# A change to a kernel

A Trainium2 kernel in Tile for eight cores. Each change is traced through the code before it is run; then its result is given, and at the end why.

## The inputs

From the reference program:

~~~python
D_MODEL = 2048
BATCH = 1
SEQ = 512
DEPTH = 1
D_MIX = D_MODEL
MLSTM_WIDTH = D_MIX // 2
MLSTM_HEADS = 4
MLSTM_HEAD_DIM = MLSTM_WIDTH // MLSTM_HEADS
MLSTM_CHUNK = 128
CONV_WIDTH = 4
S5_WIDTH = D_MIX - MLSTM_WIDTH
S5_GROUP = 16
S5_GROUPS = S5_WIDTH // S5_GROUP
S5_STATE = 64
S5_DT_MIN = 1e-3
S5_DT_MAX = 1e-1
PEER_HEADS = 8
PEER_NKEYS = 128
PEER_EXPERTS = PEER_NKEYS * PEER_NKEYS
PEER_TOPK = 16
PEER_QDIM = 256
PEER_BLOCK = 128
RMS_EPS = 1e-6
N_IN = 4 * MLSTM_WIDTH + 2 * MLSTM_HEADS + S5_WIDTH
kernel_name = 'hybrid_mlstm_s5_peer_block'
_drawn_inputs = setup_float32
def setup_float32(seed: int = 0) -> dict:
    key = jax.random.key(0)
    ks = jax.random.split(key, 24)
    f32 = jnp.float32
    nrm = lambda k, shape, s: jax.random.normal(k, shape, f32) * s
    L = DEPTH
    G, P, Hg = S5_GROUPS, S5_STATE, S5_GROUP
    f_bias = jnp.broadcast_to(jnp.linspace(3.0, 6.0, MLSTM_HEADS, dtype=f32), (L, MLSTM_HEADS))
    b_gates = jnp.concatenate([nrm(ks[3], (L, MLSTM_HEADS), 0.1),
                               f_bias + nrm(ks[4], (L, MLSTM_HEADS), 0.1)], axis=-1)
    lam_im0 = jnp.pi * jnp.arange(P, dtype=f32)
    log_dt = jax.random.uniform(ks[8], (L, G), f32, math.log(S5_DT_MIN), math.log(S5_DT_MAX))
    return dict(
        x=nrm(ks[0], (BATCH, SEQ, D_MODEL), 1.0),
        norm1_g=1.0 + nrm(ks[1], (L, D_MODEL), 0.1),
        w_in=nrm(ks[2], (L, D_MODEL, N_IN), D_MODEL ** -0.5),
        b_gates=b_gates,
        conv_qk_w=nrm(ks[5], (L, CONV_WIDTH, 2 * MLSTM_WIDTH), CONV_WIDTH ** -0.5),
        mlstm_norm_g=1.0 + nrm(ks[6], (L, MLSTM_WIDTH), 0.1),
        s5_lambda_re=-0.5 + nrm(ks[7], (L, G, P), 0.01),
        s5_lambda_im=lam_im0 + nrm(ks[9], (L, G, P), 0.01),
        s5_log_dt=log_dt,
        s5_b_re=nrm(ks[10], (L, G, P, Hg), (2 * Hg) ** -0.5),
        s5_b_im=nrm(ks[11], (L, G, P, Hg), (2 * Hg) ** -0.5),
        s5_c_re=nrm(ks[12], (L, G, Hg, P), P ** -0.5),
        s5_c_im=nrm(ks[13], (L, G, Hg, P), P ** -0.5),
        s5_d=nrm(ks[14], (L, G, Hg), 0.5),
        s5_glu_w=nrm(ks[15], (L, G, Hg, 2 * Hg), Hg ** -0.5),
        w_out=nrm(ks[16], (L, D_MIX, D_MODEL), D_MIX ** -0.5),
        norm2_g=1.0 + nrm(ks[17], (L, D_MODEL), 0.1),
        peer_wq=nrm(ks[18], (L, D_MODEL, PEER_HEADS * PEER_QDIM), D_MODEL ** -0.5),
        peer_subkeys=nrm(ks[19], (L, 2, PEER_NKEYS, PEER_QDIM // 2), (PEER_QDIM // 2) ** -0.5),
        peer_u=nrm(ks[20], (L, PEER_EXPERTS, D_MODEL), D_MODEL ** -0.5),
        peer_v=nrm(ks[21], (L, PEER_EXPERTS, D_MODEL), PEER_HEADS ** -0.5),
        final_g=1.0 + nrm(ks[22], (D_MODEL,), 0.1),
    )
def setup_float32(seed=0):
    import zlib
    import numpy as np
    out = dict(_drawn_inputs(seed))
    spreads = {}
    factors = {'s5_lambda_re': 200.0,
     's5_lambda_im': 29.312,
     's5_log_dt': 29.368,
     's5_b_re': 33.16,
     's5_b_im': 35.112,
     's5_c_re': 33.656,
     's5_c_im': 34.808}
    for name, (base, spread) in spreads.items():
        noise = np.random.default_rng([zlib.crc32(name.encode()), seed]).standard_normal(out[name].shape)
        drawn = base * np.exp(spread * noise) if base else spread * noise
        out[name] = __import__('jax').numpy.asarray(drawn.astype(out[name].dtype))
    for name, factor in factors.items():
        out[name] = (out[name] * factor).astype(out[name].dtype)
    return out
def setup_inputs():
    return {k: jnp.asarray(v).astype(jnp.bfloat16) for k, v in setup_float32(0).items()}
~~~

## The kernel

This version passes the check below. Parts that the changes do not touch are left out, as marked.

~~~python
import math
from contextlib import ExitStack
import concourse.bass as bass
from concourse import mybir
from concourse.masks import make_identity
ACT = mybir.ActivationFunctionType
ALU = mybir.AluOpType
AX = mybir.AxisListType
BF = mybir.dt.bfloat16
F32 = mybir.dt.float32
U32 = mybir.dt.uint32
GRP = [list(range(8))]
SH = ("core_a", "core_b", "hbm")
EPS = 1e-6
# ... lines 15 to 32 left out
def kernel(tc, ins, outs):
    nc = tc.nc
    v, s, g, pe = nc.vector, nc.scalar, nc.gpsimd, nc.tensor
    def dbg(name, ap):
        if DBG is not None and name in DBG:
            t = nc.dram_tensor("dbg_" + name, list(ap.shape), ap.dtype)
            nc.gpsimd.dma_start(out=t[tuple(slice(None) for _ in ap.shape)], in_=ap)
    def mm(out, lhsT, rhs, start, stop):
        pe.matmul(out, lhsT=lhsT, rhs=rhs, start=start, stop=stop, skip_group_check=True)
    def tt(out, a, b, op, e=None):
        (e or v).tensor_tensor(out=out, in0=a, in1=b, op=op)
    def ts(out, a, s1, op0, s2=None, op1=None, e=None):
        if op1 is None:
            (e or v).tensor_scalar(out=out, in0=a, scalar1=s1, scalar2=None, op0=op0)
        else:
            (e or v).tensor_scalar(out=out, in0=a, scalar1=s1, scalar2=s2, op0=op0, op1=op1)
    def stt(out, a, sc, b, op0, op1):
        v.scalar_tensor_tensor(out=out, in0=a, scalar=sc, in1=b, op0=op0, op1=op1)
    def act(out, in_, f, bias=0.0, scale=1.0, accum=None):
        if accum is None:
            s.activation(out=out, in_=in_, func=f, bias=bias, scale=scale)
        else:
            s.activation(out=out, in_=in_, func=f, bias=bias, scale=scale, accum_out=accum)
# ... lines 56 to 61 left out
    pv_ = ins["peer_v"][0]
    with tc.sbuf_pool(name="pa", bufs=1) as A, tc.psum_pool(name="psa", bufs=4) as PA, tc.psum_pool(
        name="psb", bufs=2
    ) as PB, tc.psum_pool(name="psc", bufs=2) as PC, nc.allow_non_contiguous_dma(reason="small parameter loads"), ExitStack() as tc_w:
        def ps(name="mm", dt=F32, shape=(128, 512)):
            return PA.tile(list(shape), dt, name=name, tag="mm")
        def psm(name="sm", dt=F32, shape=(128, 512)):
            return PB.tile(list(shape), dt, name=name, tag="sm")
        def psc(name="ac", dt=F32, shape=(128, 512)):
            return PC.tile(list(shape), dt, name=name, tag="ac")
# ... lines 72 to 74 left out
        idf = A.tile([128, 128], F32, name="idf")
        ones = A.tile([128, 128], BF, name="ones")
        onef = A.tile([128, 1], F32, name="onef")
        epst = A.tile([128, 1], F32, name="epst")
        ee = A.tile([128, 1], F32, name="ee")
        mh = A.tile([128, 1], F32, name="mh")
        lq = A.tile([128, 1], F32, name="lq")
        xTs = A.tile([128, 2, 512], BF, name="xTs")
        skT = A.tile([128, 256], BF, name="skT")
        g2o = A.tile([128, 2], BF, name="g2o")
        g2f = A.tile([128, 2], F32, name="g2f")
        fgt = A.tile([128, 256], BF, name="fgt")
        mine = A.tile([128, 2, 512], BF, name="mine")
        iot = A.tile([128, 128], BF, name="iot")
        iot16 = A.tile([128, 16], F32, name="iot16")
        zm = A.tile([128, 16], F32, name="zm")
# ... lines 91 to 99 stand in the diff
                    out=wi[:, :, dst:dst + n], in_=w_in[:, bass.ds(col, n) if not isinstance(col, int) else slice(col, col + n)].rearrange("(k p) n -> p k n", p=128))
            make_identity(nc, idb[:])
            make_identity(nc, idf[:])
            g.memset(ones[:], 1.0)
            g.memset(onef[:], 1.0)
            g.memset(epst[:], EPS)
            g.memset(lq[:], -math.log(16.0))
# ... lines 107 to 133 left out
            glw = B.tile([128, 2, 16], BF, name="glw")
# ... lines 135 to 154 left out
            def sm(name, shape, dt=F32, **k):
                return B.tile([128] + list(shape), dt, name=name, **k)
            with tc.manual_schedule(engines={mybir.EngineType.PE}):
# ... lines 158 to 250 left out
                vv = sm("vv", [4, 2, 128], BF)
                gt = sm("gt", [2, 4])
                pss = psc("pss", F32, (128, 4))
                pvs = [ps("pv", F32, (128, 264)) for _ in range(4)]
                for k in range(16):
                    sq = B.tile([128, 512], BF, name="sq", tag="sq", bufs=4)
# ... lines 257 to 283 left out
                qk = sm("qk", [4, 512], BF)
                def qk_mm(c):
                    col = (KC if c < 2 else QC) + (c % 2) * 128
                    pq = ps("pq")
                    for k in range(16):
                        mm(pq[:], wi[:, k, col:col + 128], xn[:, k], k == 0, k == 15)
                    return pq
                def qk_proj(c, pq=None):
                    pq = pq or qk_mm(c)
                    cj = c + 2 if c < 2 else c - 2
                    zp = B.tile([128, 515], F32, name="zp", tag="zp", bufs=2)
                    g.memset(zp[:, 0:3], 0.0)
                    tt(zp[:, 3:515], pq[:], rs[:], ALU.mult)
                    ac = B.tile([128, 512], F32, name="ac_", tag="ac", bufs=2)
                    act(ac[:], zp[:, 3:515], ACT.Copy, scale=cw[:, cj, 3:4])
                    for d in (2, 1, 0):
                        if c == 1:
                            cz = sm("cz", [512], tag="wd", bufs=2)
                            act(cz[:], zp[:, d:d + 512], ACT.Copy, scale=cw[:, cj, d:d + 1])
                            tt(ac[:], ac[:], cz[:], ALU.add, g)
                        else:
                            stt(ac[:], zp[:, d:d + 512], cw[:, cj, d:d + 1], ac[:], ALU.mult, ALU.add)
                    act(qk[:, c], ac[:], ACT.Silu)
                pq0 = qk_mm(0)
                prc = psm("prc")
                for i in range(4):
                    mm(prc[:, 128 * i:128 * i + 128], rc[:, i:i + 1].to_broadcast([128, 128]), idf[:], True, True)
                rs = sm("rs", [512])
# ... lines 312 to 317 stand in the diff
                ts(pin[:, 1:2], pin[:, 0:1], 4, ALU.logical_shift_right)
                ts(pin[:, 1:2], pin[:, 1:2], 1, ALU.bitwise_and)
                v.tensor_copy(out=par[:, 1:2], in_=pin[:, 1:2])
                ts(par[:, 0:1], par[:, 1:2], -1.0, ALU.mult, 1.0, ALU.add)
                CT = sm("CT", [2, 4, 16])
                for r in range(2):
                    cp = sm("cp", [2, 64], BF, tag="cp", bufs=2)
# ... lines 325 to 332 left out
                ts(CTn[:], CT[:, 1], -1.0, ALU.mult)
                yab = []
                for r in range(2):
                    ya, yb = sm("ya", [9, 4, 16], tag="xa", bufs=2), sm("yb", [9, 4, 16], tag="xb", bufs=2)
# ... lines 337 to 365 stand in the diff
                U4v = U4[:].rearrange("p j (c l) -> p l j c", l=8)
                Wt = sm("Wt", [2, 8, 128], BF)
                for r in range(2):
                    pw_ = psm("pwt", BF, (128, 8, 128))
                    for m in range(8):
                        pe.transpose(pw_[:, m], X[:, r, m].rearrange("q j a c -> q (j a c)"), idb[:])
                    if r:
# ... lines 373 to 401 stand in the diff
                    px = psm("px", F32, (128, 4, 64))
# ... lines 403 to 424 stand in the diff
                tt(rb[:], xin[:, 1], T[:, 1], ALU.mult, g)
                tt(R[:, 0], ra[:], rb[:], ALU.add)
                ra, rb = sm("ra", [4, 64], tag="ra", bufs=3), sm("rb", [4, 64], tag="ra", bufs=3)
                tt(ra[:], xin[:, 1], T[:, 0], ALU.mult)
                tt(rb[:], xin[:, 0], T[:, 1], ALU.mult, g)
                tt(R[:, 1], ra[:], rb[:], ALU.subtract)
                S = sm("S", [2, 4, 64], tag="xs", bufs=2)
# ... lines 432 to 436 left out
                ra, rb = sm("ra", [4, 64], tag="ra", bufs=3), sm("rb", [4, 64], tag="ra", bufs=3)
                tt(ra[:], S[:, 0], T[:, 0], ALU.mult)
                tt(rb[:], S[:, 1], T[:, 1], ALU.mult, g)
                tt(Sb[:, 0, :, 1:65], ra[:], rb[:], ALU.subtract)
                ra, rb = sm("ra", [4, 64], tag="ra", bufs=3), sm("rb", [4, 64], tag="ra", bufs=3)
# ... lines 442 to 447 stand in the diff
                so = sm("so", [512], tag="Fc")
                tt(so[:], po[:], rs[:], ALU.mult)
                act(so[:], so[:], ACT.Tanh, scale=0.5)
                ts(so[:], so[:], 1.0, ALU.add, mg[:, 0:1], ALU.mult)
                Kb = sm("Kb", [8, 128], BF)
                g.memset(Kb[:], 0.0)
                pk = psm("pk", F32, (128, 8, 32))
                for j in range(4):
                    for r in range(2):
                        mm(pk[32 * j:32 * j + 32], X[:, r, 0, j].rearrange("q a c -> q (a c)"), O[:, r, j, 0:8].rearrange("q m a c -> q m (a c)"), r == 0, r == 1)
                d5f = sm("d5f", [1])
                v.tensor_copy(out=d5f[:], in_=d5[:])
                dI = sm("dI", [128])
                ts(dI[:], idf[:], d5f[:, 0:1], ALU.mult)
                for j in range(4):
# ... lines 463 to 475 stand in the diff
                    mm(py[:, m:8], Kb[:, m], uv[:, 0:8 - m], m == 0, False)
                for l in range(8):
                    for j in range(4):
                        for r in range(2):
# ... lines 480 to 485 stand in the diff
                tg = sm("tg", [512], tag="bc")
# ... lines 487 to 534 stand in the diff
                    n *= q
                n *= 4 if dt in (F32, U32) else 2
                n = (n + 31) // 32 * 32
                t = C.tile([parts] + list(shape), dt, name=name, offset=nx[0] if at is None else at, bufs=bufs, tag=name)
                if at is None:
                    nx[0] += n * bufs
# ... lines 541 to 610 stand in the diff
                o = 128 * (b % 8)
                pu = ps("pe1")
                for k in range(16):
                    mm(pu[:], ut[:, k, o:o + 128], hTk[:, k], k == 0, k == 15)
                am = C.tile([128, 512], F32, name="am", offset=base0 + 8 * KB, tag="am", bufs=3)
                s.copy(am[:], pu[:])
                tt(am[:], am[:], rs2[:], ALU.mult, g)
                u_gelu()
                pend.append((b, am))
            pend = []
            def u_gelu():
                if pend:
                    b, am = pend.pop()
                    act(ag[:, b], am[:], ACT.Gelu)
            hres = ct("hres", [4, 256], at=base2)
            def own_rows():
                for i in range(4):
                    pt = psm("pth", F32, (128, 256))
                    for n in range(2):
                        pe.transpose(pt[:, 128 * n:128 * n + 128], hown_[:, n, 128 * i:128 * i + 128], idf[:])
# ... lines 631 to 643 left out
            def route(i):
# ... lines 645 to 660 left out
                ts(pab2[:, 0], pos[:], 4, ALU.logical_shift_right)
                ts(pab2[:, 1], pos[:], 15, ALU.bitwise_and)
                v.tensor_copy(out=pabf[:], in_=pab2[:])
                tt(eq[:], pabf[:].unsqueeze(3).to_broadcast([128, 2, 16, 16]), iot16[:].unsqueeze(1).unsqueeze(1).to_broadcast([128, 2, 16, 16]), ALU.is_equal)
# ... lines 665 to 671 stand in the diff
                ts(nm[:], nm[:], -1.0, ALU.mult)
                for i in range(4):
                    act(top[:, i], top[:, i], ACT.Exp, bias=nm[:, i:i + 1], scale=rc2[:, i:i + 1], accum=zs[:, i:i + 1])
                v.reciprocal(out=zs[:], in_=zs[:])
                for i in range(4):
                    ts(comp[:, 2, :, i], top[:, i], zs[:, i:i + 1], ALU.mult)
# ... lines 678 to 682 left out
                with tc.collective(replica_groups=GRP, shared_outs=[rt[:]], sems=1) as cx:
                    n1 = cx.remote_dma_broadcast_einops(rt[:], cmpT[:], remote_sem=cx.sems[0], rearrange="R k v (S t) -> S (R k) v t")
                    cx.wait_inc(cx.sems[0], n1, acquire=[rt[:]])
                v.tensor_copy(out=rtf[:], in_=rt[:])
            def gates(t0):
                ob = C.tile([128, 2, 8, 128], BF, name="oh", offset=base0, tag="oh", bufs=2)
                for t in range(8):
                    ts(ob[:, 0, t], iot[:], rtf[:, 1, t0 + t:t0 + t + 1], ALU.is_equal, rtf[:, 2, t0 + t:t0 + t + 1], ALU.mult)
                    ts(ob[:, 1, t], iot[:], rtf[:, 0, t0 + t:t0 + t + 1], ALU.is_equal, e=g if t % 2 else v)
                for hf in range(2):
                    pg = psm("pg", F32, (128, 4, 128))
                    for t in range(4):
                        mm(pg[:, t], ob[:, 0, 4 * hf + t], ob[:, 1, 4 * hf + t], True, True)
                    t4 = t0 + 4 * hf
                    s.copy(Gs[:, :, :, t4:t4 + 4].rearrange("p S i t -> p t S i"), pg[:].rearrange("p t (S i) -> p t S i", S=8))
# ... lines 698 to 703 stand in the diff
                    u_block(b)
                exchange_routes()
                vB = uTa[:].rearrange("p k e -> p (k e)").rearrange("p (b d) -> p b d", b=8)
# ... lines 707 to 724 left out
                with tc.collective(replica_groups=GRP, shared_outs=[Gr[:]], sems=1) as cx:
                    n1 = cx.remote_dma_broadcast_einops(
                        Gr[:].rearrange("p r i t -> p r (i t)"), Gs[:].rearrange("p r i t -> p r (i t)"), remote_sem=cx.sems[0], rearrange="R p S f -> S p R f")
                    cx.wait_inc(cx.sems[0], n1, acquire=[Gr[:]])
                v.tensor_copy(out=vB[:, 5:8, 0:1], in_=Gr[:, 0, 0:3, 0:1])
                for b in range(5, 8):
                    nc.sync.dma_start(out=vB[:, b], in_=pv_[1024 + 128 * b:1152 + 128 * b])
                u_block(14)
                u_block(15)
                u_gelu()
# ... lines 735 to 745 stand in the diff
            fs = ct("fs", [2])
            allr = [None]
            def v_mult(i):
                for hb in range(2):
                    a_ = ag[:, 8 * hb:8 * hb + 8, 128 * i:128 * i + 128].rearrange("p b (r t) -> p b r t", r=2)
                    tt(a_, a_, Gr[:, 2 * i:2 * i + 2, 8 * hb:8 * hb + 8].rearrange("p r b t -> p b r t"), ALU.mult)
# ... lines 752 to 759 left out
            def reduce_send(part, recv, c0, c1):
                with tc.collective(replica_groups=GRP, shared_outs=[recv[:, c0:c1]], sems=1) as cx:
                    n1 = cx.remote_dma_broadcast_einops(recv[:, c0:c1], part[:, c0:c1], remote_sem=cx.sems[0], rearrange="R (S p) f -> S (R p) f")
                    cx.wait_inc(cx.sems[0], n1, acquire=[recv[:, c0:c1]])
# ... lines 764 to 767 left out
            def finish_tile(i, pf):
# ... lines 769 to 776 left out
                with tc.collective(replica_groups=GRP, shared_outs=[al[:]], sems=1) as cx:
                    n1 = cx.remote_dma_broadcast_einops(al[:], res[:], remote_sem=cx.sems[0], repeat="R p f -> S p R f")
                    cx.wait_inc(cx.sems[0], n1, acquire=[al[:]])
                for c in range(8):
                    (nc.sync if c % 2 else nc.scalar).dma_start(
                        out=outs[0][0][128 * i:128 * i + 128, 256 * c:256 * c + 256].rearrange("(r t) f -> t r f", r=8),
                        in_=al[16 * c:16 * c + 16])
            with tc.manual_schedule(engines={mybir.EngineType.PE}):
# ... lines 785 to 792 stand in the diff
                            reduce_send(part, recv, 0, 1536)
                        if prev is not None and dd == 2:
                            pf = psm("pf", F32, (128, 256))
# ... lines 796 to 807 left out
~~~

## The check

Each version is built for the chip and then run in the instruction-level simulator with its race detector on. The run must end, and the outputs must be finite and agree with the reference within bounds. A version can fail by a data race, a semaphore race, a deadlock, NaN or inf, wrong values, a read of memory that it has not written, or a refusal by the build. The simulator fills memory that was never written with NaN and refuses most reads of bytes that still belong to an earlier tile. Tile gives a tile its slot at its first write; tiles of one tag take their slots in the order in which the code first writes them, while other ready work may be reordered; a deadlock over slots is found when the kernel is built.

## Change 1, to the kernel above

~~~diff
--- before.py
+++ after.py
@@ -91,9 +91,13 @@
         mown = A.tile([128, 8], F32, name="mown")
         W = tc_w.enter_context(tc.sbuf_pool(name="pw", bufs=1))
         w_o = W.tile([128, 16, 256], BF, name="w_o", offset=0)
+        KB = 1024
+        D = tc_w.enter_context(tc.sbuf_pool(name="pd", bufs=1, reuse_waits="tile"))
+        xT = D.tile([128, 16, 512], BF, name="xT", offset=0)
+        wi = D.tile([128, 16, 1032], BF, name="wi", offset=16 * KB)
+        g.iota(iot[:], pattern=[[1, 128]], base=0, channel_multiplier=0, allow_small_or_imprecise_dtypes=True)
+        g.iota(iot16[:], pattern=[[1, 16]], base=0, channel_multiplier=0, allow_small_or_imprecise_dtypes=True)
         with tc.sbuf_pool(name="s1", bufs=1) as B:
-            xT = B.tile([128, 16, 512], BF, name="xT")
-            wi = B.tile([128, 16, 1032], BF, name="wi")
             QC, KC, OC, UC, VC, GC = 0, 256, 512, 640, 768, 1024
             def wcol(dst, n, col, eng=None):
                 (eng or nc.sync).dma_start(
@@ -312,6 +316,24 @@
                 s.copy(rs[:], prc[:])
                 dbg("rs", rs[:])
                 qk_proj(0, pq0)
+                mj = sm("mj", [4])
+                g.memset(mj[:], 1.0)
+                g.affine_select(out=mj[:], in_=mj[:], pattern=[[-32, 4]], compare_op=ALU.is_ge, fill=0.0, base=0, channel_multiplier=1)
+                g.affine_select(out=mj[:], in_=mj[:], pattern=[[32, 4]], compare_op=ALU.is_ge, fill=0.0, base=31, channel_multiplier=-1)
+                pu = ps("pu")
+                for k in range(16):
+                    mm(pu[:], wi[:, k, UC:UC + 128], xn[:, k], k == 0, k == 15)
+                u5 = sm("u5", [512], BF)
+                tt(u5[:], pu[:], rs[:], ALU.mult)
+                e1 = sm("e1", [4])
+                act(e1[:], gt[:, 1], ACT.Abs)
+                ts(e1[:], e1[:], -1.0, ALU.mult)
+                tt(e1[:], ee[:].to_broadcast([128, 4]), e1[:], ALU.pow, g)
+                act(e1[:], e1[:], ACT.Ln, bias=onef[:, 0:1])
+                ts(gt[:, 1], gt[:, 1], 0.0, ALU.min)
+                tt(gt[:, 1], gt[:, 1], e1[:], ALU.subtract)
+                dbg("gt", gt[:])
+                qk_proj(1)
                 par = sm("par", [2])
                 pin = sm("pin", [2], mybir.dt.int32)
                 g.iota(pin[:, 0:1], pattern=[[0, 1]], base=0, channel_multiplier=1)
@@ -337,29 +359,6 @@
                     tt(ya[:], pw(0, 0, 9), bl(CTn[:] if r else CT[:, 0], 9), ALU.mult, g)
                     tt(yb[:], pw(1, 0, 9), bl(CT[:, 1 - r], 9), ALU.mult, g)
                     yab.append((ya, yb))
-                e1 = sm("e1", [4])
-                act(e1[:], gt[:, 1], ACT.Abs)
-                ts(e1[:], e1[:], -1.0, ALU.mult)
-                tt(e1[:], ee[:].to_broadcast([128, 4]), e1[:], ALU.pow, g)
-                act(e1[:], e1[:], ACT.Ln, bias=onef[:, 0:1])
-                ts(gt[:, 1], gt[:, 1], 0.0, ALU.min)
-                tt(gt[:, 1], gt[:, 1], e1[:], ALU.subtract)
-                dbg("gt", gt[:])
-                qk_proj(1)
-                pli, plf_ = psc("pli"), psc("plf")
-                for i in range(4):
-                    mm(plf_[:, 128 * i:128 * i + 128], gt[:, 1, i:i + 1].to_broadcast([128, 128]), idf[:], True, True)
-                for i in range(4):
-                    mm(pli[:, 128 * i:128 * i + 128], gt[:, 0, i:i + 1].to_broadcast([128, 128]), idf[:], True, True)
-                mj = sm("mj", [4])
-                g.memset(mj[:], 1.0)
-                g.affine_select(out=mj[:], in_=mj[:], pattern=[[-32, 4]], compare_op=ALU.is_ge, fill=0.0, base=0, channel_multiplier=1)
-                g.affine_select(out=mj[:], in_=mj[:], pattern=[[32, 4]], compare_op=ALU.is_ge, fill=0.0, base=31, channel_multiplier=-1)
-                pu = ps("pu")
-                for k in range(16):
-                    mm(pu[:], wi[:, k, UC:UC + 128], xn[:, k], k == 0, k == 15)
-                u5 = sm("u5", [512], BF)
-                tt(u5[:], pu[:], rs[:], ALU.mult)
                 U4 = W.tile([128, 4, 512], BF, name="U4", offset=12288)
                 for j in range(4):
                     ts(U4[:, j], u5[:], mj[:, j:j + 1], ALU.mult)
@@ -373,29 +372,15 @@
                         s.copy(Wt[:, r], pw_[:])
                     else:
                         v.tensor_copy(out=Wt[:, r], in_=pw_[:])
+                pli, plf_ = psc("pli"), psc("plf")
+                for i in range(4):
+                    mm(plf_[:, 128 * i:128 * i + 128], gt[:, 1, i:i + 1].to_broadcast([128, 128]), idf[:], True, True)
+                for i in range(4):
+                    mm(pli[:, 128 * i:128 * i + 128], gt[:, 0, i:i + 1].to_broadcast([128, 128]), idf[:], True, True)
                 Fc, bc, Mc = sm("Fc", [512], tag="Fc"), sm("bc", [512], tag="bc"), sm("Mc", [512], tag="Mc")
                 v.tensor_tensor_scan(out=Fc[:], data0=onef[:, 0:1].to_broadcast([128, 512]), data1=plf_[:], initial=0.0, op0=ALU.mult, op1=ALU.add)
                 tt(bc[:], pli[:], Fc[:], ALU.subtract)
                 v.tensor_tensor_scan(out=Mc[:], data0=bc[:], data1=bc[:], initial=0.0, op0=ALU.max, op1=ALU.max)
-                pbc = psm("pbc", F32, (128, 4))
-                for i in range(4):
-                    mm(pbc[:, i:i + 1], bc[0:1, 128 * i:128 * i + 128], onef[0:1, 0:1], True, True)
-                bcol = sm("bcol", [4])
-                v.tensor_copy(out=bcol[:], in_=pbc[:])
-                fm = bc
-                tt(fm[0:1], Fc[0:1], Mc[0:1], ALU.add)
-                pfm = psm("pfm", F32, (128, 4))
-                for i in range(4):
-                    mm(pfm[:, i:i + 1], fm[0:1, 128 * i:128 * i + 128], onef[0:1, 0:1], True, True)
-                emc = sm("emc", [4])
-                act(emc[:], pfm[:], ACT.Exp, scale=-1.0)
-                Pw = [sm("Pw%d" % i, [512 - 128 * i], BF) for i in range(4)]
-                for i in range(4):
-                    n = 512 - 128 * i
-                    wd = sm("wd", [512], tag="wd", bufs=2)
-                    ts(wd[:, 0:n], Mc[:, 128 * i:512], bcol[:, i:i + 1], ALU.subtract, 0.0, ALU.max)
-                    act(Pw[i][:], wd[:, 0:n], ACT.Exp, bias=lq[:, 0:1], scale=-1.0)
-                    g.affine_select(out=Pw[i][:, 0:128], in_=Pw[i][:, 0:128], pattern=[[1, 128]], compare_op=ALU.is_ge, fill=0.0, base=0, channel_multiplier=-1)
                 qk_proj(2)
                 xin = sm("xin", [2, 4, 64], tag="xs", bufs=2)
                 for r in range(2):
@@ -403,22 +388,18 @@
                     for l in range(8):
                         mm(px[:], Wt[:, r, 7 - l], U4v[:, l], l == 0, l == 7)
                     s.copy(xin[:, r], px[:])
-                w_q = W.tile([128, 16, 256], BF, name="w_q", offset=8192)
-                nc.sync.dma_start(out=w_q[:], in_=ins["peer_wq"][0].rearrange("(k p) n -> p k n", p=128))
-                qk_proj(3)
                 for r in range(2):
                     ya, yb = yab[r]
                     for a in range(2):
                         q = slice(64 * a, 64 * a + 64)
                         o_ = O[q, r, :, :, a, :].rearrange("q j m c -> q m j c")
-                        tt(o_, ya[q], yb[q], ALU.subtract)
-                msk = sm("msk", [8, 16], BF)
-                g.memset(msk[:], 1.0)
-                g.affine_select(out=msk[:], in_=msk[:], pattern=[[-16, 8], [0, 16]], compare_op=ALU.is_ge, fill=0.0, base=0, channel_multiplier=1)
-                g.affine_select(out=msk[:], in_=msk[:], pattern=[[16, 8], [0, 16]], compare_op=ALU.is_ge, fill=0.0, base=15, channel_multiplier=-1)
-                Gl = sm("Gl", [2, 8, 16], BF)
-                for a in range(2):
-                    tt(Gl[:, a], msk[:], glw[:, a].unsqueeze(1).to_broadcast([128, 8, 16]), ALU.mult, g)
+                        tt(o_, ya[q], yb[q], ALU.subtract, g)
+                pbc = psm("pbc", F32, (128, 4))
+                for i in range(4):
+                    mm(pbc[:, i:i + 1], bc[0:1, 128 * i:128 * i + 128], onef[0:1, 0:1], True, True)
+                bcol = sm("bcol", [4])
+                v.tensor_copy(out=bcol[:], in_=pbc[:])
+                qk_proj(3)
                 R = sm("R", [2, 4, 64], tag="xs", bufs=2)
                 ra, rb = sm("ra", [4, 64], tag="ra", bufs=3), sm("rb", [4, 64], tag="ra", bufs=3)
                 tt(ra[:], xin[:, 0], T[:, 0], ALU.mult)
@@ -442,6 +423,29 @@
                 tt(ra[:], S[:, 1], T[:, 0], ALU.mult)
                 tt(rb[:], S[:, 0], T[:, 1], ALU.mult, g)
                 tt(Sb[:, 1, :, 1:65], ra[:], rb[:], ALU.add)
+                fm = bc
+                tt(fm[0:1], Fc[0:1], Mc[0:1], ALU.add)
+                pfm = psm("pfm", F32, (128, 4))
+                for i in range(4):
+                    mm(pfm[:, i:i + 1], fm[0:1, 128 * i:128 * i + 128], onef[0:1, 0:1], True, True)
+                emc = sm("emc", [4])
+                act(emc[:], pfm[:], ACT.Exp, scale=-1.0)
+                Pw = [sm("Pw%d" % i, [512 - 128 * i], BF) for i in range(4)]
+                for i in range(4):
+                    n = 512 - 128 * i
+                    wd = sm("wd", [512], tag="wd", bufs=2)
+                    ts(wd[:, 0:n], Mc[:, 128 * i:512], bcol[:, i:i + 1], ALU.subtract, 0.0, ALU.max)
+                    act(Pw[i][:], wd[:, 0:n], ACT.Exp, bias=lq[:, 0:1], scale=-1.0)
+                    g.affine_select(out=Pw[i][:, 0:128], in_=Pw[i][:, 0:128], pattern=[[1, 128]], compare_op=ALU.is_ge, fill=0.0, base=0, channel_multiplier=-1)
+                msk = sm("msk", [8, 16], BF)
+                g.memset(msk[:], 1.0)
+                g.affine_select(out=msk[:], in_=msk[:], pattern=[[-16, 8], [0, 16]], compare_op=ALU.is_ge, fill=0.0, base=0, channel_multiplier=1)
+                g.affine_select(out=msk[:], in_=msk[:], pattern=[[16, 8], [0, 16]], compare_op=ALU.is_ge, fill=0.0, base=15, channel_multiplier=-1)
+                Gl = sm("Gl", [2, 8, 16], BF)
+                for a in range(2):
+                    tt(Gl[:, a], msk[:], glw[:, a].unsqueeze(1).to_broadcast([128, 8, 16]), ALU.mult, g)
+                w_q = W.tile([128, 16, 256], BF, name="w_q", offset=8192)
+                nc.sync.dma_start(out=w_q[:], in_=ins["peer_wq"][0].rearrange("(k p) n -> p k n", p=128))
                 po = ps("po")
                 for k in range(16):
                     mm(po[:], wi[:, k, OC:OC + 128], xn[:, k], k == 0, k == 15)
@@ -463,13 +467,10 @@
                     q = slice(32 * j, 32 * j + 32)
                     s.copy(Kb[q, :, q], pk[q])
                     tt(Kb[q, 0, q], pk[q, 0], dI[q, q], ALU.add)
-                Sx = [B.tile([128, 512 - 128 * i], BF, name="Sx%d" % i) for i in range(4)]
-                for i in range(4):
-                    n = 512 - 128 * i
-                    pq = ps("pqk")
-                    for c in range(2):
-                        mm(pq[:, 0:n], qk[:, c, 128 * i:128 * i + 128], qk[:, 2 + c, 128 * i:512], c == 0, c == 1)
-                    tt(Sx[i][:], pq[:, 0:n], Pw[i][:], ALU.mult)
+                mixT = D.tile([128, 8, 512], BF, name="mixT", offset=0)
+                ysT = D.tile([128, 8, 512], BF, name="ysT", offset=8 * KB)
+                cc1 = tc.collective(replica_groups=GRP, shared_outs=[ysT[:], mixT[:]], sems=3)
+                cx = cc1.__enter__()
                 py = psm("py", F32, (128, 8, 64))
                 uv = u5[:].rearrange("p (c l) -> p l c", l=8)
                 for m in range(8):
@@ -480,6 +481,57 @@
                             mm(py[32 * j:32 * j + 32, l], O[:, r, j, l + 1].rearrange("q a c -> q (a c)"), Sb[:, r, j, 0:64], False, l == 7 and r == 1)
                 yg = sm("yg", [512], BF, tag="sq", bufs=4)
                 act(yg[:].rearrange("p (c l) -> p l c", l=8), py[:], ACT.Gelu)
+                Sx = [B.tile([128, 512 - 128 * i], BF, name="Sx%d" % i) for i in range(4)]
+                def cols(i, h):
+                    t0 = max(128 * i, 256 * h)
+                    return t0, slice(t0 - 128 * i, 256 * h + 256 - 128 * i), 256 * h + 256 - t0
+                def scores(h):
+                    for i0 in range(0, 2 * h + 2, 2):
+                        pq = ps("pqk")
+                        for i in (i0, i0 + 1):
+                            t0, cs, n = cols(i, h)
+                            o = 256 * (i - i0)
+                            for c in range(2):
+                                mm(pq[:, o:o + n], qk[:, c, 128 * i:128 * i + 128], qk[:, 2 + c, t0:t0 + n], c == 0, c == 1)
+                            tt(Sx[i][:, cs], pq[:, o:o + n], Pw[i][:, cs], ALU.mult)
+                pn, pn2 = psc("pn"), psc("pn2")
+                dc = sm("dc", [4])
+                sqn = [B.tile([128, 512], BF, name="sqn", tag="sq", bufs=4) for _ in range(2)]
+                def numer(h):
+                    hs = slice(256 * h, 256 * h + 256)
+                    last = 2 * h + 1
+                    for a, p in ((0, pn), (1, pn2)):
+                        for i in range(last + 1):
+                            t0, cs, n = cols(i, h)
+                            mm(p[:, t0:t0 + n], vv[:, i, a], Sx[i][:, cs], i == 0, i == last)
+                    pd = psm("pd", F32, (128, 4))
+                    for i in (2 * h, last):
+                        for j in range(i + 1):
+                            mm(pd[:, i:i + 1], Sx[j][:, 128 * (i - j):128 * (i - j) + 128], ones[:, 0:1], i == 2 * h and j == 0, i == last and j == last)
+                    act(sqn[0][:, hs], pn[:, hs], ACT.Square)
+                    act(sqn[1][:, hs], pn2[:, hs], ACT.Square)
+                    d = dc[:, 2 * h:2 * h + 2]
+                    act(d, pd[:, 2 * h:2 * h + 2], ACT.Abs)
+                    tt(d, d, emc[:, 2 * h:2 * h + 2], ALU.max)
+                    stt(d, d, EPS, d, ALU.mult, ALU.mult)
+                    tt(so[:, hs], pn[:, hs], so[:, hs], ALU.mult)
+                def norm_sums(h):
+                    d = dc[:, 2 * h:2 * h + 2]
+                    pr = psm("pr", F32, (128, 4))
+                    for i in (2 * h, 2 * h + 1):
+                        for a in range(2):
+                            mm(pr[:, i:i + 1], sqn[a][:, 128 * i:128 * i + 128], ones[:, 0:1], i == 2 * h and a == 0, i == 2 * h + 1 and a == 1)
+                    stt(d, pr[:, 2 * h:2 * h + 2], 1.0 / 256, d, ALU.mult, ALU.add)
+                    ts(d, d, 1.0e-30, ALU.max)
+                    tt(d, d, mh[:].to_broadcast([128, 2]), ALU.pow, g)
+                def send_heads(h):
+                    hs = slice(256 * h, 256 * h + 256)
+                    prn = ps("prn")
+                    for i in (2 * h, 2 * h + 1):
+                        mm(prn[:, 128 * i:128 * i + 128], dc[:, i:i + 1].to_broadcast([128, 128]), idf[:], True, True)
+                    tt(mine[:, 0, hs], so[:, hs], prn[:, hs], ALU.mult)
+                    return cx.remote_dma_broadcast_einops(mixT[:, :, hs], mine[:, 0, hs], remote_sem=cx.sems[1 + h], repeat="R p t -> S p R t")
+                scores(0)
                 pab = [psm("pab") for _ in range(2)]
                 for a in (1, 0):
                     mm(pab[a][:], Gl[:, a].rearrange("p a b -> p (a b)"), yg[:], True, True)
@@ -487,48 +539,32 @@
                 act(tg[:], pab[1][:], ACT.Tanh, scale=0.5)
                 ts(tg[:], tg[:], 0.5, ALU.mult, 0.5, ALU.add)
                 tt(mine[:, 1], pab[0][:], tg[:], ALU.mult)
-                pn, pn2 = psc("pn"), psc("pn2")
-                pd = psm("pd", F32, (128, 4))
-                for i in range(4):
-                    mm(pn[:, 128 * i:512], vv[:, i, 0], Sx[i][:], i == 0, i == 3)
-                for i in range(4):
-                    mm(pn2[:, 128 * i:512], vv[:, i, 1], Sx[i][:], i == 0, i == 3)
-                for i in range(4):
-                    for j in range(i + 1):
-                        mm(pd[:, i:i + 1], Sx[j][:, 128 * (i - j):128 * (i - j) + 128], ones[:, 0:1], i == 0, i == 3 and j == 3)
-                sqn = [B.tile([128, 512], BF, name="sqn", tag="sq", bufs=4) for _ in range(2)]
-                act(sqn[0][:], pn[:], ACT.Square)
-                act(sqn[1][:], pn2[:], ACT.Square)
-                tt(so[:], pn[:], so[:], ALU.mult)
-                dc = sm("dc", [4])
-                act(dc[:], pd[:], ACT.Abs)
-                tt(dc[:], dc[:], emc[:], ALU.max)
-                stt(dc[:], dc[:], EPS, dc[:], ALU.mult, ALU.mult)
-                pr = psm("pr", F32, (128, 4))
-                for i in range(4):
-                    for a in range(2):
-                        mm(pr[:, i:i + 1], sqn[a][:, 128 * i:128 * i + 128], ones[:, 0:1], i == 0 and a == 0, i == 3 and a == 1)
-                stt(dc[:], pr[:], 1.0 / 256, dc[:], ALU.mult, ALU.add)
-                ts(dc[:], dc[:], 1.0e-30, ALU.max)
-                tt(dc[:], dc[:], mh[:].to_broadcast([128, 4]), ALU.pow, g)
-                prn = psm("prn")
-                for i in range(4):
-                    mm(prn[:, 128 * i:128 * i + 128], dc[:, i:i + 1].to_broadcast([128, 128]), idf[:], True, True)
-                tt(mine[:, 0], so[:], prn[:], ALU.mult)
+                n0 = cx.remote_dma_broadcast_einops(ysT[:], mine[:, 1], remote_sem=cx.sems[0], repeat="R p t -> S p R t")
+                scores(1)
+                numer(0)
+                norm_sums(0)
+                numer(1)
+                n1 = send_heads(0)
+                norm_sums(1)
+                n2 = send_heads(1)
+                cx.wait_inc(cx.sems[0], n0, acquire=[ysT[:]])
+                cx.wait_inc(cx.sems[1], n1, acquire=[mixT[:, :, 0:256]])
+                cx.wait_inc(cx.sems[2], n2, acquire=[mixT[:, :, 256:512]])
+                cc1.__exit__(None, None, None)
                 dbg("ys", mine[:, 1])
                 dbg("qk", qk[:])
                 dbg("hm", mine[:, 0])
-        g.iota(iot[:], pattern=[[1, 128]], base=0, channel_multiplier=0, allow_small_or_imprecise_dtypes=True)
-        g.iota(iot16[:], pattern=[[1, 16]], base=0, channel_multiplier=0, allow_small_or_imprecise_dtypes=True)
         with tc.sbuf_pool(name="s2", bufs=1, reuse_waits="tile") as C:
-            KB = 1024
-            mixT = C.tile([128, 8, 512], BF, name="mixT", offset=0)
-            ysT = C.tile([128, 8, 512], BF, name="ysT", offset=8 * KB)
-            hT = C.tile([128, 8, 2, 512], BF, name="hT", offset=16 * KB)
-            Gs = C.tile([128, 8, 16, 64], BF, name="Gs", offset=0)
-            Gr = C.tile([128, 8, 16, 64], BF, name="Gr", offset=32 * KB)
-            vA = C.tile([128, 8, 2048], BF, name="vA", offset=48 * KB)
-            nx = [80 * KB]
+            hT = D.tile([128, 8, 2, 512], BF, name="hT", offset=16 * KB)
+            hown_ = D.tile([128, 2, 512], F32, name="hmine", offset=32 * KB)
+            hg = D.tile([128, 2, 512], BF, name="hg", offset=36 * KB)
+            sq2 = D.tile([128, 2, 512], BF, name="sq2", offset=38 * KB)
+            ssrow2 = D.tile([1, 512], F32, name="ssrow2", offset=40 * KB)
+            ss82 = D.tile([8, 512], F32, name="ss82", offset=42 * KB)
+            Gs = D.tile([128, 8, 16, 64], BF, name="Gs", offset=0)
+            Gr = D.tile([128, 8, 16, 64], BF, name="Gr", offset=32 * KB)
+            vA = C.tile([128, 8, 2048], BF, name="vA", offset=0)
+            nx = [32 * KB]
             def ct(name, shape, dt=F32, parts=128, bufs=1, at=None):
                 n = 1
                 for q in shape:
@@ -541,70 +577,81 @@
                 return t
             base2 = nx[0]
             nx[0] += 4 * KB
-            ss82 = ct("ss82", [512], F32, 8, at=34 * KB)
             base0 = nx[0]
             nx[0] += 14 * KB
-            hg = ct("hg", [2, 512], BF, at=base0 + 8 * KB)
-            ssrow2 = ct("ssrow2", [512], F32, 1, at=base0 + 12 * KB)
             base1 = nx[0]
-            nx[0] += 4 * KB
-            hown_ = ct("hmine", [2, 512], at=base1)
-            with tc.collective(replica_groups=GRP, shared_outs=[ysT[:], mixT[:]], sems=2) as cx:
-                n1 = cx.remote_dma_broadcast_einops(ysT[:], mine[:, 1], remote_sem=cx.sems[0], repeat="R p t -> S p R t")
-                n2 = cx.remote_dma_broadcast_einops(mixT[:], mine[:, 0], remote_sem=cx.sems[1], repeat="R p t -> S p R t")
-                cx.wait_inc(cx.sems[0], n1, acquire=[ysT[:]])
-                cx.wait_inc(cx.sems[1], n2, acquire=[mixT[:]])
-            pw2 = [ps("pwo") for _ in range(2)]
-            for n in range(2):
-                for r in range(8):
-                    mm(pw2[n][:], w_o[:, r + 8, 128 * n:128 * n + 128], ysT[:, r], r == 0, False)
-            for n in range(2):
-                for r in range(8):
-                    mm(pw2[n][:], w_o[:, r, 128 * n:128 * n + 128], mixT[:, r], False, r == 7)
-            dbg("mixT", mixT[:])
-            prow2 = psc("prow2", F32, (1, 512))
-            for n in range(2):
-                tt(hown_[:, n], pw2[n][:], xTs[:, n], ALU.add)
-                ts(hg[:, n], hown_[:, n], g2f[:, n:n + 1], ALU.mult)
-                sq2 = ct("sq2%d" % n, [512], BF, at=base0 + 10 * KB + KB * n)
-                act(sq2[:], hown_[:, n], ACT.Square)
-                mm(prow2[:], ones[:, 0:1], sq2[:], n == 0, n == 1)
-            v.tensor_copy(out=ssrow2[:], in_=prow2[:])
-            with tc.collective(replica_groups=GRP, shared_outs=[hT[:], ss82[:]], sems=2) as cx:
-                n2 = cx.remote_dma_broadcast_einops(hT[:], hg[:], remote_sem=cx.sems[1], repeat="R p a t -> S p R a t")
-                n1 = cx.remote_dma_broadcast_einops(ss82[:], ssrow2[:], remote_sem=cx.sems[0], repeat="R p t -> S (R p) t")
-                cx.wait_inc(cx.sems[0], n1, acquire=[ss82[:]])
-                cx.wait_inc(cx.sems[1], n2, acquire=[hT[:]])
-            dbg("hT", hT[:])
+            nx[0] += 1 * KB
+            rs2 = ct("rs2", [512])
+            rc2 = ct("rc2", [4])
+            qh, ql = ct("qh", [2, 512], BF), ct("ql", [2, 512], BF)
             hTk = hT[:].rearrange("p r a t -> p (r a) t")
-            rs2 = ct("rs2", [512])
-            p = psm("prs2")
-            rc2 = ct("rc2", [4])
-            for i in range(4):
-                mm(p[:, i:i + 1], ss82[:, 128 * i:128 * i + 128], onef[0:8, 0:1], True, True)
-            ts(rc2[:], p[:, 0:4], 1.0 / 2048, ALU.mult, EPS, ALU.add)
-            tt(rc2[:], rc2[:], mh[:].to_broadcast([128, 4]), ALU.pow, g)
-            for b in range(8):
-                v.tensor_copy(out=vA[:, b, 0:1], in_=rc2[:, 0:1])
-                nc.sync.dma_start(out=vA[:, b], in_=pv_[128 * b:128 * b + 128])
-            base3 = nx[0]
-            qh, ql = ct("qh", [2, 512], BF), ct("ql", [2, 512], BF)
-            for n in range(2):
+            man = tc.manual_schedule(engines={mybir.EngineType.PE})
+            man.__enter__()
+            cc2 = tc.collective(replica_groups=GRP, shared_outs=[hT[:], ss82[:]], sems=4)
+            cx = cc2.__enter__()
+            incs = []
+            for h in range(2):
+                hs = slice(256 * h, 256 * h + 256)
+                pw2 = [ps("pwo") for _ in range(2)]
+                for n in range(2):
+                    for r in range(8):
+                        mm(pw2[n][:, 0:256], w_o[:, r + 8, 128 * n:128 * n + 128], ysT[:, r, hs], r == 0, False)
+                prow2 = psc("prow2", F32, (1, 512))
+                for n in range(2):
+                    for r in range(8):
+                        mm(pw2[n][:, 0:256], w_o[:, r, 128 * n:128 * n + 128], mixT[:, r, hs], False, r == 7)
+                    tt(hown_[:, n, hs], pw2[n][:, 0:256], xTs[:, n, hs], ALU.add)
+                    ts(hg[:, n, hs], hown_[:, n, hs], g2f[:, n:n + 1], ALU.mult)
+                    act(sq2[:, n, hs], hown_[:, n, hs], ACT.Square)
+                for n in range(2):
+                    mm(prow2[:, 0:256], ones[:, 0:1], sq2[:, n, hs], n == 0, n == 1)
+                s.copy(ssrow2[:, hs], prow2[:, 0:256])
+                incs.append(cx.remote_dma_broadcast_einops(hT[:, :, :, hs], hg[:, :, hs], remote_sem=cx.sems[2 * h], repeat="R p a t -> S p R a t"))
+                incs.append(cx.remote_dma_broadcast_einops(ss82[:, hs], ssrow2[:, hs], remote_sem=cx.sems[2 * h + 1], repeat="R p t -> S (R p) t"))
+            for h in range(2):
+                hs = slice(256 * h, 256 * h + 256)
+                cx.wait_inc(cx.sems[2 * h], incs[2 * h], acquire=[hT[:, :, :, hs]])
+                cx.wait_inc(cx.sems[2 * h + 1], incs[2 * h + 1], acquire=[ss82[:, hs]])
+            cc2.__exit__(None, None, None)
+            psco = [psc("psco", F32, (128, 2, 2, 128)) for _ in range(2)]
+            def queries(h, n):
+                hs = slice(256 * h, 256 * h + 256)
                 pq = ps("pqq")
                 for k in range(16):
-                    mm(pq[:], w_q[:, k, 128 * n:128 * n + 128], hTk[:, k], k == 0, k == 15)
-                s.copy(qh[:, n], pq[:])
-                tt(ql[:, n], pq[:], qh[:, n], ALU.subtract)
-            prc = psm("prc2")
-            for i in range(4):
-                mm(prc[:, 128 * i:128 * i + 128], rc2[:, i:i + 1].to_broadcast([128, 128]), idf[:], True, True)
-            s.copy(rs2[:], prc[:])
-            psco = [psc("psco", F32, (128, 2, 2, 128)) for _ in range(2)]
-            for i in range(4):
-                for a in range(2):
-                    o_ = psco[i // 2][:, i % 2, a]
-                    mm(o_, qh[:, a, 128 * i:128 * i + 128], skT[:, 128 * a:128 * a + 128], True, False)
-                    mm(o_, ql[:, a, 128 * i:128 * i + 128], skT[:, 128 * a:128 * a + 128], False, True)
+                    mm(pq[:, 0:256], w_q[:, k, 128 * n:128 * n + 128], hTk[:, k, hs], k == 0, k == 15)
+                s.copy(qh[:, n, hs], pq[:, 0:256])
+                tt(ql[:, n, hs], pq[:, 0:256], qh[:, n, hs], ALU.subtract)
+            def rstd2(h):
+                hs = slice(256 * h, 256 * h + 256)
+                p = psm("prs2")
+                for i in (0, 1):
+                    mm(p[:, i:i + 1], ss82[:, 256 * h + 128 * i:256 * h + 128 * i + 128], onef[0:8, 0:1], True, True)
+                d = rc2[:, 2 * h:2 * h + 2]
+                ts(d, p[:, 0:2], 1.0 / 2048, ALU.mult, EPS, ALU.add)
+                tt(d, d, mh[:].to_broadcast([128, 2]), ALU.pow, g)
+            def bcast2(h):
+                prc = psm("prc2")
+                for i in (2 * h, 2 * h + 1):
+                    mm(prc[:, 128 * i:128 * i + 128], rc2[:, i:i + 1].to_broadcast([128, 128]), idf[:], True, True)
+                s.copy(rs2[:, 256 * h:256 * h + 256], prc[:, 256 * h:256 * h + 256])
+            def key_scores(h):
+                for i in (2 * h, 2 * h + 1):
+                    for a in range(2):
+                        o_ = psco[i // 2][:, i % 2, a]
+                        mm(o_, qh[:, a, 128 * i:128 * i + 128], skT[:, 128 * a:128 * a + 128], True, False)
+                        mm(o_, ql[:, a, 128 * i:128 * i + 128], skT[:, 128 * a:128 * a + 128], False, True)
+            queries(0, 0)
+            queries(0, 1)
+            rstd2(0)
+            queries(1, 0)
+            key_scores(0)
+            queries(1, 1)
+            rstd2(1)
+            for b in range(8):
+                v.tensor_copy(out=vA[:, b, 0:1], in_=rc2[:, 2:3])
+                nc.sync.dma_start(out=vA[:, b], in_=pv_[128 * b:128 * b + 128])
+            bcast2(0)
+            man.__exit__(None, None, None)
             ag = W.tile([128, 16, 512], BF, name="ag", offset=0)
             def u_block(b):
                 ut = uTa if b < 8 else uTb
@@ -665,7 +712,7 @@
                 tt(eq[:], eq[:], idxf[:].unsqueeze(2).to_broadcast([128, 2, 16, 16]), ALU.mult)
                 v.tensor_reduce(out=comp[:, 0:2, :, i], in_=eq[:], axis=AX.X, op=ALU.add)
                 tt(nm[:, i:i + 1], tp[:, 0:1], rc2[:, i:i + 1], ALU.mult)
-            cmpT = ct("cmpT", [3, 512], BF, 16, at=base3)
+            cmpT = ct("cmpT", [3, 512], BF, 16)
             rt = ct("rt", [3, 64], BF)
             rtf = ct("rtf", [3, 64])
             def exchange_routes():
@@ -698,6 +745,9 @@
             with tc.manual_schedule(engines={mybir.EngineType.PE, mybir.EngineType.Activation, mybir.EngineType.SP}):
                 for b in range(4):
                     u_block(b)
+                    if b == 0:
+                        key_scores(1)
+                        bcast2(1)
                     route(b)
                 own_rows()
                 for b in range(4, 8):
@@ -735,11 +785,11 @@
             dbg("act", ag[:])
             sel = ct("sel", [2, 32], BF)
             gs16 = ct("gs16", [128])
-            g.memset(sel[:], 0.0)
+            ts(sel[:], rs2[:, 0:64].rearrange("p (a b) -> p a b", a=2), 0.0, ALU.mult, e=g)
             for hf in range(2):
                 for r in range(8):
                     g.affine_select(out=sel[:, hf, 16 * hf:16 * hf + 16], in_=sel[:, hf, 16 * hf:16 * hf + 16], pattern=[[-1, 16]], compare_op=ALU.not_equal, fill=1.0, base=-16 * r, channel_multiplier=1)
-            g.memset(gs16[:], 0.0)
+            ts(gs16[:], rs2[:, 0:128], 0.0, ALU.mult, e=g)
             for r in range(-7, 8):
                 g.affine_select(out=gs16[:], in_=gs16[:], pattern=[[-1, 128]], compare_op=ALU.not_equal, fill=1.0, base=16 * r, channel_multiplier=1)
             fsq = ct("fsq", [256], BF)
@@ -785,8 +835,8 @@
                 prev = None
                 for i in range(4):
                     v_mult(i)
-                    part = C.tile([128, 2048], BF, name="part", offset=0, tag="part", bufs=2)
-                    recv = C.tile([128, 2048], BF, name="recv", offset=8 * KB, tag="recv", bufs=2)
+                    part = D.tile([128, 2048], BF, name="part", offset=0, tag="part", bufs=2)
+                    recv = D.tile([128, 2048], BF, name="recv", offset=8 * KB, tag="recv", bufs=2)
                     for dd in range(4):
                         v_block(i, dd, part)
                         if i == 3 and dd == 2:
~~~

### Trace

**Step 1. Hunks in order.**
- 91: new pool `D` (`reuse_waits="tile"`); `xT` at 0 and `wi` at 16 KiB move into it; the `iot`/`iot16` iotas move up.
- 312, 337: `mj`, `pu`/`u5`, the `e1` chain and `qk_proj(1)` move ahead of the S5 power work.
- 373, 403, 442: `pli`/`plf_` (tag "ac"), `pbc`, `pfm`, `Pw`, `Gl` and the `w_q` load move later; `o_` goes to GpSimd.
- 463, 480, 487: `mixT`/`ysT` placed in `D`; the collective is entered by hand with 3 sems; scores, numerators, norms and sends run in two halves of 256 columns.
- 541: stage-two tiles in `D`; `vA` at 0 of `C`; the second collective has 4 sems; queries, `rc2`, `rs2` and key scores become per-half functions.
- 665: `cmpT` loses its `at`.
- 698: `key_scores(1)` and `bcast2(1)` run inside the `u_block` loop at `b == 0`.
- 735, 785: `sel`/`gs16` are zeroed through `rs2`; `part`/`recv` move to `D`.

**Step 2. `D` layout in bytes.** `xT` is 16·512·2 = 16384, at 0..16384. `wi` is 16·1032·2 = 33024, at 16384..49408. `mixT` 0..8192 and `ysT` 8192..16384 lie over `xT`. `hT` is 16..32 KiB, `hown_` 32..36, `hg` 36..38, `sq2` 38..40, `ssrow2` 40..42, `ss82` 42..44, all over `wi`. `Gs` is 0..16 KiB and `Gr` 32..48 KiB. The last printed read of `wi` is the `po` matmul, which the code writes before `cc1`; `hT` is first written after it. `Gr` lies over `hown_`, whose reader `own_rows()` comes before the gate exchange. The overlaps run in code order.

**Step 3. Tags "Fc", "bc" and "sq".** Could `so` (tag "Fc") be first written while `Fc` is still to be read? The last read of `Fc` is `tt(fm[0:1], Fc[0:1], Mc[0:1], ALU.add)`, now placed before `po` and `so`. `tg` (tag "bc") follows the `pfm` matmuls that read `fm`. `pbc` reads `bc` before `fm` overwrites row 0. For "sq", `yg` is written first, then `sqn[0]` and `sqn[1]`, with four slots. No cycle shows.

**Step 4. `cols` and `scores` by hand.** h=0: i=0 gives t0=0, slice 0:256, n=256; i=1 gives t0=128, slice 0:128, n=128, with o=256. h=1: i=0 gives slice 256:512; i=1 gives 128:384, the end of `Sx[1]` (384 wide); i=2 gives 0:256; i=3 gives t0=384, slice 0:128. Each piece of `Sx` is written once. Two groups share the `pq` bank, but the first is finished before the second starts, and the Trainium skill's PSUM page says that `first_mm` clears bits and not data.

**Step 5. `numer`.** In `pn`, h=0 covers columns 0:256 with start at i=0 and stop at i=1; h=1 restarts at columns 256:512. The finished half keeps its data. `pd` starts once per half, at i=2h, j=0; the other column's bits are then clear, so its first matmul overwrites. Only columns 2h and 2h+1 are read. `pn` of h=1 shares a bank with the reads of h=0, and Tile serialises accesses of two engines to one bank.

**Step 6. "sm" and "ac" slots with PE in code order.** The sm order is `pk`, `py`, `pab[1]`, `pab[0]`, `pd`, `pr`, `pd`, `pr`. `py` is freed by the Gelu into `yg`, which the `pab` matmuls read anyway. Each later tile is freed by ScalarE or VectorE work that needs no later PE instruction. The ac order is `pli`/`plf_`, `pn`/`pn2`, two `prow2`, two `psco`; every release comes before the next demand. No deadlock is visible. Lines 764 to 807 are partly omitted and are not judged.

**Step 7. Collectives.** In `cc1` the sends are `n0` on sems[0], `n1` on sems[1] and `n2` on sems[2], each waited once with its own count. In `cc2` sems[2h] carries `hT` and sems[2h+1] carries `ss82`, with `incs[0..3]` in the same order. No semaphore is shared by two streams.

**Step 8. `rc2` halves.** `rstd2(0)` writes 0:2 and `rstd2(1)` writes 2:4, both before `man.__exit__`. The `vA` gate reads `rc2[:, 2:3]` after `rstd2(1)`. `key_scores(0)` reads `qh`/`ql` columns 0:256, written by `queries(0, 0)` and `queries(0, 1)`. `key_scores(1)` comes after `queries(1, 1)`, and `route(2)`, the first visible index of the second pair, comes later still.

**Step 9. `rs2` halves.** Who writes `rs2[:, 256:512]`, and who reads it first? `bcast2(h)` ends in `s.copy(rs2[:, 256 * h:256 * h + 256], prc[:, 256 * h:256 * h + 256])`. Before the loop only `bcast2(0)` is called, so columns 0:256 are written. The loop at `b == 0` first calls `u_block(b)`. Its body does 16 matmuls into `pu`, then `s.copy(am[:], pu[:])`, then `tt(am[:], am[:], rs2[:], ALU.mult, g)`. That operand is all 512 columns. Only after the call returns come `key_scores(1)` and `bcast2(1)`, which write 256:512.

Could the pending list delay the multiply? `pend` defers only `act(ag[:, b], am[:], ACT.Gelu)`; the multiply is issued directly in `u_block`. Could the scheduler place the write first? The read comes earlier in the code, so Tile's dependency tracking makes the later copy into `rs2` wait for it as a write after a read. ScalarE is also in manual order there, and the `bcast2(1)` copy is written after the `am` copy. The half is therefore unwritten at the first multiply on every schedule.

**Step 10. What those bytes hold.** `rs2` is a new tile of `C` at 32+4+14+1 = 51 KiB in that pool. `C` opens after `B` of stage one closes, so the region probably held stage-one tiles; otherwise it is NaN fill. The removed code wrote the whole tile with `s.copy(rs2[:], prc[:])` ahead of every `u_block`, and nothing in the new lines replaces that for the upper half. Blocks 1 to 3 come after `bcast2(1)` and are fine; block 0 is not.

**Step 11. Remaining places.** `sel` and `gs16` read `rs2[:, 0:64]` and `rs2[:, 0:128]`, both in the written half, on GpSimd in SBUF, which is legal. `o_` on GpSimd has SBUF operands only. `part` and `recv` at 0..16 KiB of `D` lie over `Gs`, which was sent before `v_mult`. `cmpT`, without `at`, takes its own space.

**Step 12. Weighing.** The printed lines show one certain fault: `u_block(0)` multiplies by `rs2[:]` while columns 256:512 have never been written in that tile. The forecast is that the simulator will refuse that read as unwritten or another tile's bytes. NaN spreading from `ag[:, 0]` is the second form it could take. No build deadlock was found that would come earlier.

Verdict before the run: it reads memory that it has not written, or goes out of bounds (chance of passing: 4 in 100).

### Result

The version read memory that it had not written, or went out of bounds.

~~~text
concourse.bass_interp.WorkerFailure: Worker process crashed during simulation: 1 (exit code 1), 2 (exit code 1), 3 (exit code 1), 4 (exit code 1), 5 (exit code 1), 6 (exit code 1), 7 (exit code 1), 8 (exit code 1)
Worker 1 raised RuntimeError: Attempt to read data for sbuf tensor rs2_1085 (id: 169) accessed memory that's potentially conflicting with
- Wt_653 (line 160, id: 112)
(The other workers' errors are in this exception's `raised`, and on stderr.)
~~~

## Trying a fix

Step 9 found this fault. The refused read of `rs2_1085` is the 512-column multiply in `u_block(0)`; `Wt_653` is the stage-one tile under it, as step 10 supposed. The repair must write columns 256:512 first, and `rc2[:, 2:4]` is ready before `man.__exit__`.

~~~diff
--- before.py
+++ after.py
@@ -652,4 +652,5 @@
                 nc.sync.dma_start(out=vA[:, b], in_=pv_[128 * b:128 * b + 128])
             bcast2(0)
+            bcast2(1)
             man.__exit__(None, None, None)
             ag = W.tile([128, 16, 512], BF, name="ag", offset=0)
@@ -748,5 +749,4 @@
                     if b == 0:
                         key_scores(1)
-                        bcast2(1)
                     route(b)
                 own_rows()
~~~

Both halves of `rs2` are now written before any `u_block`, so the multiply depends on both copies. The second `prc2` takes an "sm" slot that ScalarE frees without later PE work, so no new deadlock shows. The half-wise reads of `qh`, `ql`, `rc2`, `dc` and `psco` follow their writes. The main risk is a second fault in the reshaped collectives or in `D`, hidden until now because the simulation stopped early. Chance of passing: 77 in 100.

The patched version passed the check.

The run confirms that the early second copy is enough and that the check finds no second fault behind it; a chip was not tried. The patch cures the fault. In code order the two matmuls of `bcast2(1)`, one per 128-column piece, which wait for `rc2[:, 2:4]`, now precede the 16 of `u_block(0)`, though only its multiply needs them. `key_scores(1)` keeps its place.

## Why change 1 failed

The deciding rule comes from the check's statement: the simulator refuses most reads of bytes that still belong to an earlier tile, and the multiply in `u_block(0)` is one of them. Before the change one copy, `s.copy(rs2[:], prc[:])`, filled the whole tile ahead of every `u_block`, so a whole-tile reader was safe.

By the code a chip would be harmed as well (not run): 256 columns of `am` for block 0 would be scaled by leftover bytes and go through Gelu into `ag`.

The trace in hindsight. The forecast was right, and step 9 decided it. Step 10 left open what the bytes held, "probably held stage-one tiles; otherwise it is NaN fill"; the message settled that for the former. Its offset recounts: 32+4+14+1 = 51 KiB. Step 12's "NaN spreading" did not occur; it was offered as a second form only. Steps 6 and 7 are borne out by the patched version, which built and passed with the halved collectives. Step 2's "The last printed read of `wi`" rests on printed lines alone, and step 6 sets the left-out lines aside. Step 1 has one slip: it lists the stage-two tiles of `D` and `vA` at 0 of `C` under hunk 541, while the diff prints them in hunk 487; nothing later rests on it.

To carry over. When a tile that was written whole is split into halves written at different points, check for every reader that still takes the whole tile that both writes come before its first trip in code order.
